# A change to a kernel

A Trainium2 kernel in raw Bass. Each change is traced through the code before it is run; then its result is given, and at the end why.

## The inputs

From the reference program:

~~~python
D_MODEL = 2048
BATCH = 1
SEQ = 512
DEPTH = 1
HEAD_DIM = 64
N_MIX_HEADS = D_MODEL // HEAD_DIM
MIX_WIDTH = N_MIX_HEADS * HEAD_DIM
A_HEADS = N_MIX_HEADS // 4
A_KV_HEADS = 2
A_WINDOW = 128
A_BLOCK = 128
B_HEADS = N_MIX_HEADS // 4
MOBA_BLOCK = 256
MOBA_TOPK = 3
MOBA_Q_CHUNK = 32
C_HEADS = N_MIX_HEADS - A_HEADS - B_HEADS
C_PATTERNS = ((128, 1), (512, 4), (2048, 16))
MEM_LEN = 256
X_HEADS = 4
X_HEAD_DIM = 128
X_WIDTH = X_HEADS * X_HEAD_DIM
D_FF = -(-8 * D_MODEL // (3 * 256)) * 256
EPS = 1e-5
SPLIT_WIDTHS = (A_HEADS * HEAD_DIM, A_KV_HEADS * HEAD_DIM, A_KV_HEADS * HEAD_DIM,
                B_HEADS * HEAD_DIM, B_HEADS * HEAD_DIM, B_HEADS * HEAD_DIM,
                C_HEADS * HEAD_DIM, C_HEADS * HEAD_DIM, C_HEADS * HEAD_DIM)
IN_WIDTH = sum(SPLIT_WIDTHS)
kernel_name = 'hybrid_swa_moba_dilated_trunk'
_drawn_inputs = setup_inputs
def setup_inputs(seed: int = 0) -> dict:
    key = jax.random.key(seed)
    ks = jax.random.split(key, 20)
    f32 = jnp.float32
    def w(k, fan_in, fan_out):
        return jax.random.normal(k, (DEPTH, fan_in, fan_out), f32) * fan_in ** -0.5
    def gain(k, n):
        return 1.0 + 0.02 * jax.random.normal(k, (DEPTH, n), f32)
    return {
        'x': jax.random.normal(ks[0], (BATCH, SEQ, D_MODEL), f32),
        'mem': jax.random.normal(ks[1], (BATCH, MEM_LEN, D_MODEL), f32),
        'norm_mix': gain(ks[2], D_MODEL),
        'w_in': w(ks[3], D_MODEL, IN_WIDTH),
        'sinks': 0.5 * jax.random.normal(ks[4], (DEPTH, A_HEADS), f32),
        'gain_a': gain(ks[5], A_HEADS * HEAD_DIM),
        'gain_b': gain(ks[6], B_HEADS * HEAD_DIM),
        'gain_c': gain(ks[7], C_HEADS * HEAD_DIM),
        'w_out': w(ks[8], MIX_WIDTH, D_MODEL),
        'norm_xattn': gain(ks[9], D_MODEL),
        'norm_mem': gain(ks[10], D_MODEL),
        'wq_x': w(ks[11], D_MODEL, X_WIDTH),
        'wk_x': w(ks[12], D_MODEL, X_WIDTH),
        'wv_x': w(ks[13], D_MODEL, X_WIDTH),
        'wo_x': w(ks[14], X_WIDTH, D_MODEL),
        'norm_ffn': gain(ks[15], D_MODEL),
        'w_gate': w(ks[16], D_MODEL, D_FF),
        'w_up': w(ks[17], D_MODEL, D_FF),
        'w_down': w(ks[18], D_FF, D_MODEL),
        'norm_final': 1.0 + 0.02 * jax.random.normal(ks[19], (D_MODEL,), f32),
    }
def setup_inputs(seed=0):
    import zlib
    import numpy as np
    out = dict(_drawn_inputs(seed))
    spreads = {}
    factors = {'sinks': 4.393,
     'gain_a': 7.423,
     'gain_b': 7.189,
     'gain_c': 5.29,
     'norm_xattn': 8.0,
     'norm_mem': 8.0,
     'norm_ffn': 4.946,
     'norm_final': 2.917}
    for name, (base, spread) in spreads.items():
        noise = np.random.default_rng([zlib.crc32(name.encode()), seed]).standard_normal(out[name].shape)
        drawn = base * np.exp(spread * noise) if base else spread * noise
        out[name] = __import__('jax').numpy.asarray(drawn.astype(out[name].dtype))
    for name, factor in factors.items():
        out[name] = (out[name] * factor).astype(out[name].dtype)
    return out
~~~

## The kernel

This version passes the check below. Parts that the changes do not touch are left out, as marked.

~~~python
from contextlib import ExitStack
import concourse.bass as bass
from concourse import mybir
F32 = mybir.dt.float32
F32R = mybir.dt.float32r
ACT = mybir.ActivationFunctionType
ALU = mybir.AluOpType
AX_X = mybir.AxisListType.X
P = 128
SEQ = 512
D_MODEL = 2048
KT = D_MODEL // P
TB = SEQ // P
HEAD_DIM = 64
# ... lines 15 to 19 left out
UT = 8
NJ = 4
CH = 4
# ... lines 23 to 25 left out
LOWEST = -3.0e38
B_PAIRS, C_PAIRS, A_PAIRS = 4, 8, 4
BC_PAIRS = B_PAIRS + C_PAIRS
PAIRS = BC_PAIRS + A_PAIRS
MIX_SCALE = HEAD_DIM ** -0.5
# ... lines 31 to 33 left out
Q_KA = Q_BC + BC_PAIRS
Q_VA = Q_KA + 1
Q_QA = Q_VA + 1
Q_OUT = Q_QA + 1
# ... lines 38 to 42 left out
G_MIX, G_OUT, G_X, G_MEM, G_FFN, G_FIN = (KT * n for n in range(6))
N_GAINS = 6 * KT
S_X, S_B, S_C, S_A, S_H1, S_MEM, S_H2, S_FIN = range(1, 9)
R_X, R_XCOL, R_B, R_C, R_A, R_H1, R_MEM, R_MEMCOL, R_H2, R_FIN = range(1, 11)
SLOT_X, SLOT_B, SLOT_C, SLOT_A, SLOT_H1, SLOT_MEM, SLOT_H2, SLOT_FIN = 0, 1, 0, 1, 0, 1, 0, 1
# ... lines 48 to 50 left out
        self.rows, self.cols, self.banks = rows, cols, banks
# ... lines 52 to 56 left out
    cols={0: (0, 0, 2), 1: (256, 1, 2), 2: (512, 2, 2), 3: (768, 3, 1)}, banks=2)
CAUSAL = Layout(
    rows=[(3, 0, 512, 0, 0), (2, 0, 384, 512, 128), (0, 0, 128, 896, 384), (1, 0, 256, 1024, 256)],
    cols={0: (0, 0, 4), 1: (512, 1, 3), 3: (896, 3, 1), 2: (1024, 2, 2)}, banks=3)
E_COLS = 1280
def build(nc, xT, memT, stream, gains, sinks, bias_table, identity, outT):
    with ExitStack() as ctx:
        def sb(stack, name, shape, dt=F32):
            return stack.enter_context(nc.sbuf_tensor(name, shape, dt))
        def sem(name):
            return ctx.enter_context(nc.semaphore(name))
        w_raw = sb(ctx, "w_raw", [P, NJ, UT * P])
        w_hi = sb(ctx, "w_hi", [P, NJ, UT * P], F32R)
        w_lo = sb(ctx, "w_lo", [P, NJ, UT * P], F32R)
        act_hi = sb(ctx, "act_hi", [P, KT, SEQ], F32R)
        act_lo = sb(ctx, "act_lo", [P, KT, SEQ], F32R)
        rstd = sb(ctx, "rstd", [P, SEQ])
        root = sb(ctx, "root", [P, SEQ])
        square_sum = sb(ctx, "square_sum", [P, 2, SEQ])
        squares = sb(ctx, "squares", [P, 2, SEQ])
        proj_raw = sb(ctx, "proj_raw", [P, SEQ])
        ident = sb(ctx, "ident", [P, P], F32R)
# ... lines 79 to 84 left out
        rstd_col = small[:, 5:9]
# ... lines 86 to 93 left out
        with ExitStack() as mixing:
# ... lines 95 to 102 left out
            v_hi = sb(mixing, "v_hi", [P, TB, P], F32R)
            v_lo = sb(mixing, "v_lo", [P, TB, P], F32R)
            bias = sb(mixing, "bias", [P, 2, SEQ])
            vo = sb(mixing, "vo", [P, PAIRS, SEQ])
# ... lines 107 to 131 left out
        ps = ctx.enter_context(nc.psum_tensor("ps", [P, 8, SEQ], F32))
# ... lines 133 to 135 left out
        w_used = [sem(f"w_used{j}") for j in range(NJ)]
# ... lines 137 to 140 left out
        x_again_landed = sem("x_again_landed")
        mem_landed = sem("mem_landed")
        bias_landed = [sem(f"bias_landed{n}") for n in range(2)]
# ... lines 144 to 151 stand in the diff
        out_squared = sem("out_squared")
        out_square_added = sem("out_square_added")
        norm_summed = sem("norm_summed")
        norm_root = sem("norm_root")
        norm_ready = sem("norm_ready")
        v_copied = sem("v_copied")
        v_hi_done = sem("v_hi_done")
        v_lo_done = sem("v_lo_done")
        proj_raw_done = sem("proj_raw_done")
# ... lines 161 to 166 stand in the diff
        scored = [[sem(f"scored{n}_{b}") for b in range(3)] for n in range(2)]
        max_taken = sem("max_taken")
# ... lines 169 to 175 left out
        turned = [[sem(f"turned{n}_{b}") for b in range(3)] for n in range(2)]
# ... lines 177 to 179 left out
        out_copied = [sem(f"out_copied{n}") for n in range(2)]
# ... lines 181 to 211 left out
        def passed(eng, semaphore, count):
            if not isinstance(count, int) or count > 0:
                eng.wait_ge(semaphore, count)
# ... lines 215 to 219 left out
        def k_event(pair):
            return 2 * min(pair, BC_PAIRS) + 1 if isinstance(pair, int) else 2 * pair + 1
        def q_event(pair):
            return BC_PAIRS + pair + 2 if isinstance(pair, int) and pair > BC_PAIRS else 2 * pair + 2
        def fill_quad(pair):
            return pair + (Q_BC + 1)
        def at(pair, n):
            return isinstance(pair, int) and pair == n
# ... lines 228 to 232 left out
        def head_bank(n, b):
            return 2 + 3 * n + b
# ... lines 235 to 249 left out
        def _(pool):
# ... lines 251 to 253 left out
            def load_bias(pair):
                for n in range(2):
                    if not isinstance(pair, int) or pair > 0:
                        pool.wait_ge(neg_ready[n], pair)
                    pool.dma_start(bias[:, n, :], bias_table[bass.ds(pair * 2 + n, 1)].rearrange("a p n -> (a p) n"))\
                        .then_inc(bias_landed[n], 16)
# ... lines 260 to 263 left out
            def add_squares(base, slot, width):
                for k in range(KT):
# ... lines 266 to 268 left out
                    nc.gpsimd.tensor_tensor(square_sum[:, slot, :width], square_sum[:, slot, :width],
                                            squares[:, k % 2, :width], ALU.add).then_inc(square_added, 1)
# ... lines 271 to 274 left out
            def add_out_squares(slot, pair):
                for n in range(2):
                    pool.wait_ge(out_copied[n], pair + 1)
                passed(pool, out_square_added, pair)
                nc.gpsimd.tensor_tensor(squares[:, 0, :], one(vo, pair), one(vo, pair), ALU.mult).then_inc(out_squared, 1)
                pool.wait_ge(out_squared, pair + 1)
                nc.gpsimd.tensor_tensor(square_sum[:, slot, :], square_sum[:, slot, :], squares[:, 0, :],
                                        ALU.add).then_inc(out_square_added, 1)
            load_bias(1)
            add_out_squares(SLOT_B, 0)
            with pool.Fori(1, B_PAIRS) as pair:
                load_bias(pair + 1)
                add_out_squares(SLOT_B, pair)
            clear_sum(SLOT_C, S_X, 2)
# ... lines 289 to 297 stand in the diff
            pool.wait_ge(act_lo_done, 2 * KT)
            pool.dma_start(mem_raw[:, :, :], memT.rearrange("(k p) n -> p k n", p=P)).then_inc(mem_landed, 16)
            clear_sum(SLOT_H1, S_C, 4)
# ... lines 301 to 307 left out
            pool.wait_ge(norm_ready, R_FIN)
            for n in range(KT):
                if out_engine[n] == 1:
                    pool.wait_ge(gained, n + 1)
                    nc.gpsimd.tensor_tensor(h[:, n, :], h[:, n, :], rstd[:, :], ALU.mult).then_inc(out_ready[1], 1)
        @block.scalar
        def _(act):
# ... lines 315 to 320 left out
            act.dma_start(proj_raw[:, 0:P], identity).then_inc(tables_landed, 16)
            def split(q, j):
                act.wait_ge(w_landed[j], q * 16 + 16)
                passed(act, w_used[j], q)
                nc.scalar.activation(w_hi[:, j, :], w_raw[:, j, :], ACT.Copy).then_inc(w_hi_done[j], 1)
            def scaled_hi(k, src, column):
                nc.scalar.activation(one(act_hi, k), src, ACT.Copy, scale=gain_col(column, k)).then_inc(act_hi_done, 1)
            def gain_col(column, k):
                if isinstance(k, int):
                    return gain[:, column + k:column + k + 1]
                return gain[:, bass.ds(k + column, 1)]
# ... lines 332 to 340 stand in the diff
                    act.wait_ge(proj_raw_done, k_event(pair))
                    nc.scalar.activation(k_twice[rows_of(n), n, :], proj_raw[rows_of(n), :], ACT.Copy)\
                        .then_inc(proj_hi_done[n], 1)
                for n in range(2):
                    last = nc.scalar.activation(k_twice[rows_of(1 - n), n, :], proj_raw[rows_of(n), :], ACT.Copy)
                last.then_inc(k_doubled, 1)
            def q_hi(pair):
                for n in range(2):
# ... lines 349 to 356 stand in the diff
                act.wait_ge(x_landed[u], 16)
                for k in (2 * u, 2 * u + 1):
# ... lines 359 to 362 left out
            nc.scalar.activation(ident[:, :], proj_raw[:, 0:P], ACT.Copy).then_inc(ident_set, 1)
            for u in range(2 * NJ, NJ * (Q_BC + 1) + 3):
# ... lines 365 to 368 left out
                if u < NJ * Q_BC + NJ and u % 8 == 3:
                    group = u // 8 - 1
                    act.wait_ge(w_used[3], 2 * group + 2)
                    act.wait_ge(norm_ready, R_XCOL)
                    for b in range(TB):
                        slots = vo[:, NJ * group:NJ * (group + 1), b * P:(b + 1) * P]
                        nc.scalar.activation(slots, ps[:, 4 * (group % 2) + b, :].rearrange("p (s n) -> p s n", n=P),
                                             ACT.Copy, scale=rstd_col[:, b:b + 1]).then_inc(v_copied, 1)
                if u == NJ * Q_BC + 5:
                    k_hi(0)
            q_hi(0)
            def stage_v(pair):
                if at(pair, 0):
                    act.wait_ge(v_copied, 3 * TB)
                else:
                    own_wait(act, pair)
                    act.wait_ge(mixed[1], pair)
# ... lines 386 to 397 stand in the diff
                    nc.scalar.activation(sink_exp[n], sink_arg[n], ACT.Exp)
                for i, _, w, c, _ in layout(pair).rows:
                    last = nc.scalar.activation(probs[n][:, c:c + w], probs[n][:, c:c + w], ACT.Exp,
                                                bias=neg_max[n][:, i:i + 1], accum_out=row_sum[n][:, i:i + 1])
                last.then_inc(exp_done[n], 1)
# ... lines 403 to 409 stand in the diff
                for i, _, w, c, _ in lay.rows:
                    last = nc.scalar.activation(probs_hi[:, c:c + w], probs[n][:, c:c + w], ACT.Copy,
                                                scale=row_inv[n][:, i:i + 1])
                last.then_inc(probs_hi_done[n], 1)
            def turned_hi(n, pair, lay=None):
                lay = lay or layout(pair)
                for b in range(lay.banks):
                    act.wait_ge(turned[n][b], pair + 1)
                    w = lay.widths[b]
                    nc.scalar.activation(probsT_hi[:, b * SEQ:b * SEQ + w], ps[:, head_bank(n, b), :w], ACT.Copy)\
                        .then_inc(pT_hi_done[n][b], 1)
            def copy_out(n, pair):
                own_wait(act, pair)
                act.wait_ge(mixed[n], pair + 1)
                rows = rows_of(n)
                dst = vo[rows, pair, :] if isinstance(pair, int) else \
# ... lines 426 to 493 stand in the diff
            def square_h(count, n):
                act.wait_ge(square_added, count - 1)
                nc.scalar.activation(squares[:, n % 2, :], h[:, n, :], ACT.Square).then_inc(squared, 1)
# ... lines 497 to 504 stand in the diff
                    own_wait(act, g)
                    act.wait_ge(h_added, g * 2 + (m + 1))
# ... lines 507 to 513 stand in the diff
                    act.wait_ge(w_used[k % NJ], Q_MEM + k // NJ)
                nc.scalar.activation(mem_hi[:, k % 4, :], mem_raw[:, k, :], ACT.Copy,
                                     scale=gain_col(G_MEM, k)).then_inc(mem_hi_done, 1)
# ... lines 517 to 519 left out
            out_quad(KT // 2 - 1, (0, 1, 2))
            act.wait_ge(w_used[3], Q_MEM)
# ... lines 522 to 529 left out
            def x_query_hi(n):
                act.wait_ge(xq_raw_done, n + 1)
                nc.scalar.activation(xq_hi[:, :], proj_raw[:, :], ACT.Copy).then_inc(xq_hi_done, 1)
# ... lines 533 to 538 left out
            for b in range(MB):
                nc.scalar.activation(vm_hi[:, b, :], ps[:, 6 + b, :], ACT.Copy,
                                     scale=rstd_col[:, b:b + 1]).then_inc(vm_hi_done, 1)
# ... lines 542 to 615 left out
        def _(dve):
            def split(q, j):
                dve.wait_ge(w_hi_done[j], q + 1)
                nc.vector.tensor_tensor(w_lo[:, j, :], w_raw[:, j, :], w_hi[:, j, :].bitcast(F32), ALU.subtract)\
                    .then_inc(w_lo_done[j], 1)
            def scaled_lo(event, k, src, column):
                dve.wait_ge(act_hi_done, event)
# ... lines 623 to 625 left out
            def invert(event, dst, src):
                dve.wait_ge(norm_root, event)
                nc.vector.reciprocal(dst, src).then_inc(norm_ready, 1)
# ... lines 629 to 634 left out
            def stage_v(pair):
                dve.wait_ge(v_hi_done, pair + 1)
                nc.vector.tensor_tensor(v_lo[:, :, :].rearrange("p b n -> p (b n)"), one(vo, pair),
                                        v_hi[:, :, :].rearrange("p b n -> p (b n)").bitcast(F32), ALU.subtract)\
# ... lines 639 to 657 stand in the diff
                                            k_twice[rows_of(n), n, :].bitcast(F32), ALU.subtract)\
                        .then_inc(proj_lo_done[n], 1)
# ... lines 660 to 666 stand in the diff
                                            q_both[rows_of(n), n, :].bitcast(F32), ALU.subtract)\
                        .then_inc(proj_lo_done[n], 1)
            for u in range(2 * NJ, NJ * (Q_BC + 1) + 3):
                split(u // NJ, u % NJ)
                if u == 9:
                    invert(R_X, rstd[:, :], root[:, :])
                    invert(R_XCOL, rstd_col, root_col)
                    dve.wait_ge(norm_ready, R_X)
# ... lines 675 to 677 left out
            def maxima(n, pair, with_sink):
                lay = layout(pair)
                landed = in_register(dve, pair * 16 + 16)
                count = in_register(dve, pair + 1)
                bank = -1
                col = 2 * (pair - BC_PAIRS) + n if with_sink else 0
                for m, (i, _, w, c, bias_at) in enumerate(lay.rows):
                    if c // SEQ != bank:
                        bank = c // SEQ
# ... lines 687 to 690 left out
                    first = sink[:, col:col + 1] if with_sink else LOWEST
# ... lines 692 to 701 left out
            def invert_sums(n, pair, with_sink):
                dve.wait_ge(exp_done[n], pair + 1)
                if with_sink:
                    nc.vector.tensor_tensor(row_sum[n], row_sum[n], sink_exp[n], ALU.add).then_inc(sink_added, 1)
                    dve.wait_ge(sink_added, 2 * (pair - BC_PAIRS) + n + 1)
                nc.vector.reciprocal(row_inv[n], row_sum[n]).then_inc(inv_done[n], 1)
            def normalized_lo(n, pair):
                dve.wait_ge(probs_hi_done[n], pair + 1)
                for i, _, w, c, _ in layout(pair).rows:
                    last = nc.vector.scalar_tensor_tensor(probs_lo[:, c:c + w], probs[n][:, c:c + w], row_inv[n][:, i:i + 1],
                                                          probs_hi[:, c:c + w].bitcast(F32), ALU.mult, ALU.subtract)
                last.then_inc(probs_lo_done[n], 1)
            def turned_lo(n, pair, lay=None):
                lay = lay or layout(pair)
                for b in range(lay.banks):
                    dve.wait_ge(pT_hi_done[n][b], pair + 1)
                    w = lay.widths[b]
# ... lines 719 to 802 stand in the diff
                nc.vector.scalar_tensor_tensor(mem_lo[:, k % 4, :], mem_raw[:, k, :], gain[:, G_MEM + k:G_MEM + k + 1],
                                               mem_hi[:, k % 4, :].bitcast(F32), ALU.mult, ALU.subtract)\
# ... lines 805 to 807 left out
            out_quad(KT // 2 - 1, (0, 1))
            for k in range(KT):
# ... lines 810 to 813 left out
                if k == 7:
                    invert(R_H1, rstd[:, :], root[:, :])
                    dve.wait_ge(norm_ready, R_H1)
            def x_query_raw(n):
                dve.wait_ge(w_used[2 * (n % 2) + 1], Q_XQ + n // 2 + 1)
# ... lines 819 to 946 left out
        def _(pe):
            def product(out, l_hi, l_lo, r_hi, r_lo, start, stop, **more):
                nc.tensor.matmul(out, l_hi, r_hi, start=start, stop=False, **more)
                nc.tensor.matmul(out, l_hi, r_lo, start=False, stop=False, **more)
                return nc.tensor.matmul(out, l_lo, r_hi, start=False, stop=stop, **more)
            def unit_ready(q, j):
                pe.wait_ge(w_lo_done[j], q + 1)
# ... lines 954 to 965 left out
            def sum_squares(sums, bank, width=SEQ, cols=None):
                last = nc.tensor.matmul(ps[:, bank, :width], ones[:, :], sums, start=True, stop=True)
                if cols:
                    col_bank, first, blocks = cols
                    for b in range(blocks):
                        last = nc.tensor.matmul(ps[:, col_bank, first + b:first + b + 1], sums[:, b * P:(b + 1) * P],
                                                ones[:, 0:1], start=True, stop=True)
                last.then_inc(norm_summed, 1)
            for group in range(3):
# ... lines 975 to 978 left out
                for u in range(2 * NJ):
# ... lines 980 to 985 left out
                    for b in range(TB):
                        for t in range(2):
# ... lines 988 to 990 left out
                            tok = slice(b * P, (b + 1) * P)
                            cols = slice(t * SEQ, (t + 1) * SEQ)
# ... lines 993 to 1000 left out
            def scores(n, pair, lay):
# ... lines 1002 to 1004 left out
                for m, (i, first_key, w, c, _) in enumerate(lay.rows):
# ... lines 1006 to 1008 left out
                    tok = slice(i * P, (i + 1) * P)
# ... lines 1010 to 1015 left out
            def turn(n, pair, lay):
# ... lines 1017 to 1025 left out
                for x, (dst, src) in enumerate(blocks):
# ... lines 1027 to 1030 left out
                    if x == len(blocks) - 1 or blocks[x + 1][0] // SEQ != b:
                        last.then_inc(turned[n][b], 1)
            def mix(n, pair, lay):
                out = ps[:, head_bank(n, 2), :]
                if lay.banks < 3:
                    pe.wait_ge(out_copied[n], pair)
                    if pair == BC_PAIRS:
                        pe.wait_ge(norm_root, (R_B, R_C)[n])
                for b in reversed(range(lay.banks)):
                    pe.wait_ge(pT_lo_done[n][b], pair + 1)
                order = sorted(lay.cols)
                for j in order:
                    c, i0, count = lay.cols[j]
                    w = count * P
                    last = product(out[:, i0 * P:i0 * P + w], v_hi[:, j, :], v_lo[:, j, :],
# ... lines 1046 to 1130 stand in the diff
                    pe.wait_ge(h_added, KT)
                    pe.wait_ge(square_added, 2 * KT)
                    sum_squares(square_sum[:, SLOT_H1, :], 0)
                unit_ready(Q_MEM + k // NJ, j)
                pe.wait_ge(mem_lo_done, k + 1)
                m = k % 4
                for n in range(X_HEADS):
                    cols = slice(n * P, (n + 1) * P)
                    product(ps[:, 2 + n, :MEM_LEN], w_hi[:, j, cols], w_lo[:, j, cols], mem_hi[:, m, :], mem_lo[:, m, :],
                            k == 0, k == KT - 1)
                for b in range(MB):
                    tok = slice(b * P, (b + 1) * P)
                    last = product(ps[:, 6 + b, :], mem_hi[:, m, tok], mem_lo[:, m, tok], w_hi[:, j, X_HEADS * P:],
                                   w_lo[:, j, X_HEADS * P:], k == 0, k == KT - 1)
                last.then_inc(w_used[j], 1)
            def x_query(n, halves=(0, 1)):
                if n == 1:
                    pe.wait_ge(norm_root, R_MEMCOL)
# ... lines 1149 to 1152 left out
            def x_scores(n):
                pe.wait_ge(xq_lo_done, n + 1)
                pe.wait_ge(km_lo_done, X_HEADS)
                for i in range(TB):
                    tok = slice(i * P, (i + 1) * P)
# ... lines 1158 to 1167 left out
            def x_mix(n):
# ... lines 1169 to 1172 left out
                cols = slice(n * P, (n + 1) * P)
# ... lines 1174 to 1194 left out
            def narrow_quads(q, r_hi, r_lo, slot, added):
                for u in range(2 * NJ):
# ... lines 1197 to 1199 left out
                    for m in range(2):
                        for k in range(CH):
                            cols = slice((m * CH + k) * P, (m * CH + k + 1) * P)
# ... lines 1203 to 1254 left out
        return np.concatenate(parts, axis=1)
# ... lines 1256 to 1258 left out
    at, parts = 0, []
# ... lines 1260 to 1262 left out
    qa, ka, va, qb, kb, vb, qc, kc, vc = parts
    heads = [x for p in range(A_PAIRS) for x in (p, p + A_PAIRS)]
    qa = qa.reshape(D_MODEL, 2 * A_PAIRS, HEAD_DIM)[:, heads].reshape(D_MODEL, a_w)
    units = []
# ... lines 1267 to 1324 left out
~~~

## The check

Each version is built for the chip and then run in the instruction-level simulator with its race detector on. The run must end, and the outputs must be finite and agree with the reference within bounds. A version can fail by a data race, a semaphore race, a deadlock, NaN or inf, wrong values, a read of memory that it has not written, or a refusal by the build. The simulator fills memory that was never written with NaN and refuses most reads of bytes that still belong to an earlier tile.

## Change 1, to the kernel above

~~~diff
--- before.py
+++ after.py
@@ -144,8 +144,9 @@
         consts_set = sem("consts_set")
         act_hi_done = sem("act_hi_done")
         act_lo_done = sem("act_lo_done")
-        out_scaled = sem("out_scaled")
+        out_scaled_a = sem("out_scaled_a")
         out_scaled_b = sem("out_scaled_b")
+        out_scaled_c = sem("out_scaled_c")
         squared = sem("squared")
         square_added = sem("square_added")
         square_sum_clear = sem("square_sum_clear")
@@ -161,6 +162,8 @@
         proj_hi_done = [sem(f"proj_hi_done{n}") for n in range(2)]
         proj_lo_done = [sem(f"proj_lo_done{n}") for n in range(2)]
         k_doubled = sem("k_doubled")
+        va_raw_done = sem("va_raw_done")
+        va_turned = sem("va_turned")
         xq_raw_done = sem("xq_raw_done")
         xq_hi_done = sem("xq_hi_done")
         xq_lo_done = sem("xq_lo_done")
@@ -289,9 +292,16 @@
             with pool.Fori(B_PAIRS, BC_PAIRS) as pair:
                 load_bias(pair + 1)
                 add_out_squares(SLOT_C, pair)
+            load_bias(BC_PAIRS + 1)
             clear_sum(SLOT_A, S_B, 3)
+            def scale_outs(done, event, inverse, first, count):
+                pool.wait_ge(norm_ready, event)
+                for t in range(first, first + count):
+                    nc.gpsimd.tensor_tensor(vo[:, t, :], vo[:, t, :], inverse, ALU.mult).then_inc(done, 1)
+            scale_outs(out_scaled_b, R_B, root[:, :], 0, B_PAIRS)
+            scale_outs(out_scaled_c, R_C, squares[:, 1, :], B_PAIRS, C_PAIRS)
             for pair in range(BC_PAIRS, PAIRS):
-                if pair + 1 < PAIRS:
+                if BC_PAIRS < pair < PAIRS - 1:
                     load_bias(pair + 1)
                 add_out_squares(SLOT_A, pair)
             pool.dma_start(h[:, :, :], xT.rearrange("(k p) n -> p k n", p=P)).then_inc(x_again_landed, 16)
@@ -332,9 +342,9 @@
             def square(count, src, width=SEQ):
                 passed(act, square_added, count - 1)
                 nc.scalar.activation(squares[:, count % 2, :width], src, ACT.Square).then_inc(squared, 1)
-            def take_root(summed, event, dst, src, n_features):
+            def take_root(summed, event, dst, src, n_features, inverted=None):
                 act.wait_ge(norm_summed, summed)
-                passed(act, norm_ready, event - 1)
+                passed(act, norm_ready, event - 1 if inverted is None else inverted)
                 nc.scalar.activation(dst, src, ACT.Sqrt, bias=eps, scale=1.0 / n_features).then_inc(norm_root, 1)
             def k_hi(pair):
                 for n in range(2):
@@ -349,8 +359,6 @@
                     act.wait_ge(proj_raw_done, q_event(pair))
                     nc.scalar.activation(q_both[rows_of(n), n, :], proj_raw[rows_of(n), :], ACT.Copy)\
                         .then_inc(proj_hi_done[n], 1)
-            def turn_count(pair, b):
-                return pair + 1
             act.wait_ge(gains_landed, 16)
             for u in range(2 * NJ):
                 split(u // NJ, u % NJ)
@@ -386,12 +394,10 @@
                 nc.scalar.activation(v_hi[:, :, :].rearrange("p b n -> p (b n)"), one(vo, pair), ACT.Copy)\
                     .then_inc(v_hi_done, 1)
             def stage_va():
-                act.wait_ge(w_used[1], Q_VA + 1)
+                act.wait_ge(va_turned, 1)
                 act.wait_ge(mixed[1], BC_PAIRS)
-                for b in range(TB):
-                    last = nc.scalar.activation(v_hi[:, b, :], ps[:, 1, b * P:(b + 1) * P], ACT.Copy,
-                                                scale=rstd_col[:, b:b + 1])
-                last.then_inc(v_hi_done, 1)
+                nc.scalar.activation(v_hi[:, :, :].rearrange("p b n -> p (b n)"), ps[:, 1, :], ACT.Copy)\
+                    .then_inc(v_hi_done, 1)
             def exponentials(n, pair, with_sink):
                 act.wait_ge(neg_ready[n], pair + 1)
                 if with_sink:
@@ -403,7 +409,7 @@
             def normalized_hi(n, pair):
                 lay = layout(pair)
                 if n == 1:
-                    act.wait_ge(turned[0][lay.banks - 1], turn_count(pair, lay.banks - 1))
+                    act.wait_ge(turned[0][lay.banks - 1], pair + 1)
                 else:
                     passed(act, turned[1][1], pair)
                 act.wait_ge(inv_done[n], pair + 1)
@@ -426,68 +432,75 @@
                     vo[rows, bass.ds(pair, 1), :].rearrange("p a n -> p (a n)")
                 nc.scalar.activation(dst, ps[rows, head_bank(n, 2), :], ACT.Copy).then_inc(out_copied[n], 1)
             def out_hi(t):
-                if C_PAIRS <= t < BC_PAIRS:
+                if t < C_PAIRS:
+                    act.wait_ge(out_scaled_c, t + 1)
+                elif t < BC_PAIRS:
                     act.wait_ge(out_scaled_b, t - C_PAIRS + 1)
                 else:
-                    act.wait_ge(out_scaled, t + 1 if t < C_PAIRS else t + 1 - B_PAIRS)
+                    act.wait_ge(out_scaled_a, t - BC_PAIRS + 1)
                 scaled_hi(t, vo[:, OUT_ORDER[t], :], G_OUT)
             def cycle(pair):
                 f = fill_quad(pair)
-                first, a = at(pair, 0), isinstance(pair, int) and pair >= BC_PAIRS
-                before = pair - 1
-                if not first:
-                    turned_hi(1, before)
-                    copy_out(1, before)
-                if not a:
-                    stage_v(pair)
-                exponentials(0, pair, a)
+                if not at(pair, 0):
+                    turned_hi(1, pair - 1)
+                    copy_out(1, pair - 1)
+                stage_v(pair)
+                exponentials(0, pair, False)
                 normalized_hi(0, pair)
-                if not (at(pair, PAIRS - 1) or at(pair, PAIRS - 2)):
-                    split(Q_QA if at(pair, BC_PAIRS + 1) else f, 3)
-                exponentials(1, pair, a)
-                if not a or pair == BC_PAIRS:
-                    split(f + 1, 0)
-                    split(f + 1, 1)
-                    if a:
-                        stage_va()
-                        take_root(S_B, R_B, root[:, :], ps[:, 4, :], B_PAIRS * P)
-                    else:
-                        k_hi(pair + 1)
-                    turned_hi(0, pair)
-                    normalized_hi(1, pair)
-                    split(f + 1, 2)
+                split(f, 3)
+                exponentials(1, pair, False)
+                split(f + 1, 0)
+                split(f + 1, 1)
+                turned_hi(0, pair)
+                normalized_hi(1, pair)
+                k_hi(pair + 1)
+                split(f + 1, 2)
+                copy_out(0, pair)
+                q_hi(pair + 1)
+            def last_cycle(m):
+                pair = BC_PAIRS + m
+                turned_hi(1, pair - 1)
+                for t in {2: range(4), 3: range(C_PAIRS, BC_PAIRS)}.get(m, ()):
+                    if t % 4 == 0:
+                        act.wait_ge(w_used[2 if t < UT else 3], Q_QA + 1)
+                    out_hi(t)
+                copy_out(1, pair - 1)
+                exponentials(0, pair, True)
+                normalized_hi(0, pair)
+                if m < 2:
+                    split(Q_VA + m, 3)
+                if m == 2:
+                    for t in range(4, C_PAIRS):
+                        out_hi(t)
+                exponentials(1, pair, True)
+                if m == 0:
+                    take_root(S_B, R_B, root[:, :], ps[:, 4, :], B_PAIRS * P)
+                    take_root(S_C, R_C, squares[:, 1, :], ps[:, 7, :], C_PAIRS * P, R_B - 1)
+                early, late = ((Q_QA, 0), (Q_OUT, 0), (Q_OUT, 2), (Q_OUT + 1, 0))[m], \
+                    ((Q_QA, 1), (Q_OUT, 1), (Q_OUT, 3), (Q_OUT + 1, 1))[m]
+                split(*early)
+                turned_hi(0, pair)
+                if m == 0:
+                    stage_va()
+                normalized_hi(1, pair)
+                if m == 0:
+                    split(*late)
+                    split(Q_QA, 2)
                     copy_out(0, pair)
-                    if a:
-                        act.wait_ge(out_scaled_b, B_PAIRS)
-                        take_root(S_C, R_C, root[:, :], ps[:, 7, :], C_PAIRS * P)
                     q_hi(pair + 1)
-                elif pair < PAIRS - 1:
-                    j = 2 * (pair - BC_PAIRS - 1)
-                    split(Q_OUT, j)
-                    turned_hi(0, pair)
-                    normalized_hi(1, pair)
-                    split(Q_OUT, j + 1)
-                    q_hi(pair + 1)
+                else:
+                    if m < 3:
+                        q_hi(pair + 1)
                     copy_out(0, pair)
-                else:
-                    for t in range(4):
-                        out_hi(t)
-                    turned_hi(0, pair)
-                    normalized_hi(1, pair)
-                    for t in range(4, 8):
-                        out_hi(t)
-                    split(Q_OUT + 1, 0)
-                    copy_out(0, pair)
-                    split(Q_OUT + 1, 1)
+                    split(*late)
             cycle(0)
             with act.Fori(1, BC_PAIRS) as pair:
                 cycle(pair)
-            for pair in range(BC_PAIRS, PAIRS):
-                cycle(pair)
+            for m in range(A_PAIRS):
+                last_cycle(m)
             turned_hi(1, PAIRS - 1)
             copy_out(1, PAIRS - 1)
-            for t in range(C_PAIRS, BC_PAIRS):
-                out_hi(t)
+            act.wait_ge(out_scaled_b, B_PAIRS)
             take_root(S_A, R_A, root[:, :], ps[:, 5, :], A_PAIRS * P)
             for t in range(BC_PAIRS, PAIRS):
                 out_hi(t)
@@ -497,8 +510,7 @@
             def out_quad(g, units):
                 q = g + (Q_OUT + 1)
                 for j in units:
-                    if j < 3:
-                        split(q, j)
+                    split(q, j)
                 for m in range(2):
                     if m:
                         split(q, 3)
@@ -507,7 +519,10 @@
                     act.wait_ge(square_added, g * 2 + (KT + m - 1))
                     nc.scalar.activation(squares[:, m, :], one(h, g * 2 + m), ACT.Square).then_inc(squared, 1)
             out_quad(0, (2,))
-            with act.Fori(1, KT // 2 - 1) as g:
+            for j in range(2):
+                split(Q_OUT + 2, j)
+            out_quad(1, (2,))
+            with act.Fori(2, KT // 2 - 1) as g:
                 out_quad(g, (0, 1, 2))
             def mem_part(k):
                 if k >= 4:
@@ -639,19 +654,17 @@
                     .then_inc(v_lo_done, 1)
             def stage_va():
                 dve.wait_ge(v_hi_done, BC_PAIRS + 1)
-                for b in range(TB):
-                    last = nc.vector.scalar_tensor_tensor(v_lo[:, b, :], ps[:, 1, b * P:(b + 1) * P], rstd_col[:, b:b + 1],
-                                                          v_hi[:, b, :].bitcast(F32), ALU.mult, ALU.subtract)
-                last.then_inc(v_lo_done, 1)
+                nc.vector.tensor_tensor(v_lo[:, :, :].rearrange("p b n -> p (b n)"), ps[:, 1, :],
+                                        v_hi[:, :, :].rearrange("p b n -> p (b n)").bitcast(F32), ALU.subtract)\
+                    .then_inc(v_lo_done, 1)
             def proj_scaled(event, q, j, bank, scale):
                 dve.wait_ge(w_used[j], q + 1)
                 for n in range(2):
                     passed(dve, proj_lo_done[n], event - 1)
-                nc.vector.scalar_tensor_tensor(proj_raw[:, :], ps[:, bank, :], scale, rstd[:, :], ALU.mult, ALU.mult)\
-                    .then_inc(proj_raw_done, 1)
+                return nc.vector.scalar_tensor_tensor(proj_raw[:, :], ps[:, bank, :], scale, rstd[:, :], ALU.mult, ALU.mult)
             def key(pair, q, bank=1):
                 e = k_event(pair)
-                proj_scaled(e, q, 1, bank, 1.0)
+                proj_scaled(e, q, 1, bank, 1.0).then_inc(proj_raw_done, 1)
                 for n in range(2):
                     dve.wait_ge(proj_hi_done[n], e)
                     nc.vector.tensor_tensor(k_lo[rows_of(n), :], proj_raw[rows_of(n), :],
@@ -660,7 +673,7 @@
             def query(pair, q, j=3, bank=0):
                 e = q_event(pair)
                 dve.wait_ge(k_doubled, min(pair, BC_PAIRS) + 1 if isinstance(pair, int) else pair + 1)
-                proj_scaled(e, q, j, bank, MIX_SCALE)
+                proj_scaled(e, q, j, bank, MIX_SCALE).then_inc(proj_raw_done, 1)
                 for n in range(2):
                     dve.wait_ge(proj_hi_done[n], e)
                     nc.vector.tensor_tensor(q_both[rows_of(1 - n), n, :], proj_raw[rows_of(n), :],
@@ -719,84 +732,86 @@
                     nc.vector.tensor_tensor(probsT_lo[:, b * SEQ:b * SEQ + w], ps[:, head_bank(n, b), :w],
                                             probsT_hi[:, b * SEQ:b * SEQ + w].bitcast(F32), ALU.subtract)\
                         .then_inc(pT_lo_done[n][b], 1)
-            def scale_outs(event, done, first, count):
-                dve.wait_ge(norm_root, event)
-                nc.vector.reciprocal(root[:, :], root[:, :]).then_inc(norm_ready, 1)
-                dve.wait_ge(norm_ready, event)
-                for t in range(first, first + count):
-                    nc.vector.tensor_tensor(vo[:, t, :], vo[:, t, :], root[:, :], ALU.mult).then_inc(done, 1)
             def out_lo(t):
                 scaled_lo(KT + t + 1, t, vo[:, OUT_ORDER[t], :], G_OUT)
             def cycle(pair):
                 f = fill_quad(pair)
-                first, a = at(pair, 0), isinstance(pair, int) and pair >= BC_PAIRS
-                if not first:
+                if not at(pair, 0):
                     turned_lo(1, pair - 1)
-                maxima(0, pair, a)
-                if not a:
-                    stage_v(pair)
-                maxima(1, pair, a)
-                invert_sums(0, pair, a)
+                maxima(0, pair, False)
+                stage_v(pair)
+                maxima(1, pair, False)
+                invert_sums(0, pair, False)
                 normalized_lo(0, pair)
-                if not (at(pair, PAIRS - 1) or at(pair, PAIRS - 2)):
-                    split(Q_QA if at(pair, BC_PAIRS + 1) else f, 3)
-                invert_sums(1, pair, a)
-                if not a or pair == BC_PAIRS:
-                    split(f + 1, 0)
-                    split(f + 1, 1)
-                    if a:
-                        stage_va()
-                    else:
-                        key(pair + 1, f)
-                    turned_lo(0, pair)
-                    normalized_lo(1, pair)
-                    split(f + 1, 2)
-                    if a:
-                        scale_outs(R_B, out_scaled_b, 0, B_PAIRS)
-                    query(pair + 1, f)
-                elif pair < PAIRS - 1:
-                    j = 2 * (pair - BC_PAIRS - 1)
-                    split(Q_OUT, j)
-                    turned_lo(0, pair)
-                    normalized_lo(1, pair)
-                    split(Q_OUT, j + 1)
-                    query(pair + 1, Q_QA, j + 1, BC_PAIRS + 2 - pair)
-                    if pair == BC_PAIRS + 1:
-                        scale_outs(R_C, out_scaled, B_PAIRS, C_PAIRS)
+                split(f, 3)
+                invert_sums(1, pair, False)
+                split(f + 1, 0)
+                split(f + 1, 1)
+                turned_lo(0, pair)
+                normalized_lo(1, pair)
+                key(pair + 1, f)
+                split(f + 1, 2)
+                query(pair + 1, f)
+            def last_cycle(m):
+                pair = BC_PAIRS + m
+                turned_lo(1, pair - 1)
+                for t in {2: range(4), 3: range(C_PAIRS, BC_PAIRS)}.get(m, ()):
+                    out_lo(t)
+                maxima(0, pair, True)
+                maxima(1, pair, True)
+                invert_sums(0, pair, True)
+                normalized_lo(0, pair)
+                if m < 2:
+                    split(Q_VA + m, 3)
+                if m == 2:
+                    for t in range(4, C_PAIRS):
+                        out_lo(t)
+                invert_sums(1, pair, True)
+                if m == 0:
+                    proj_scaled(q_event(pair) + 1, Q_VA, 1, 1, 1.0).then_inc(va_raw_done, 1)
+                early, late = ((Q_QA, 0), (Q_OUT, 0), (Q_OUT, 2), (Q_OUT + 1, 0))[m], \
+                    ((Q_QA, 1), (Q_OUT, 1), (Q_OUT, 3), (Q_OUT + 1, 1))[m]
+                split(*early)
+                turned_lo(0, pair)
+                if m == 0:
+                    stage_va()
+                normalized_lo(1, pair)
+                if m == 0:
+                    invert(R_B, root[:, :], root[:, :])
+                    invert(R_C, squares[:, 1, :], squares[:, 1, :])
+                    split(*late)
+                    split(Q_QA, 2)
+                    query(pair + 1, Q_VA)
                 else:
-                    for t in range(4):
-                        out_lo(t)
-                    turned_lo(0, pair)
-                    normalized_lo(1, pair)
-                    for t in range(4, 8):
-                        out_lo(t)
-                    split(Q_OUT + 1, 0)
-                    split(Q_OUT + 1, 1)
+                    if m < 3:
+                        query(pair + 1, Q_QA, 2 * m - 1, 2 - m)
+                    split(*late)
             cycle(0)
             with dve.Fori(1, BC_PAIRS) as pair:
                 cycle(pair)
-            for pair in range(BC_PAIRS, PAIRS):
-                cycle(pair)
+            for m in range(A_PAIRS):
+                last_cycle(m)
             turned_lo(1, PAIRS - 1)
-            for t in range(C_PAIRS, BC_PAIRS):
-                out_lo(t)
-            dve.wait_ge(out_scaled, C_PAIRS)
-            scale_outs(R_A, out_scaled, BC_PAIRS, A_PAIRS)
+            invert(R_A, root[:, :], root[:, :])
+            dve.wait_ge(norm_ready, R_A)
+            for t in range(BC_PAIRS, PAIRS):
+                nc.vector.tensor_tensor(vo[:, t, :], vo[:, t, :], root[:, :], ALU.mult).then_inc(out_scaled_a, 1)
             for t in range(BC_PAIRS, PAIRS):
                 out_lo(t)
             def add_to_h(n, bank):
                 nc.vector.tensor_tensor(one(h, n), ps[:, bank, :], one(h, n), ALU.add).then_inc(h_added, 1)
             dve.wait_ge(x_again_landed, 16)
-            def out_quad(g, units):
+            def out_quad(g, units, banks=(0, 1)):
                 q = g + Q_OUT
                 for j in units:
                     split(q + 1, j)
                 for m in range(2):
                     dve.wait_ge(w_used[2 + m], q + 1)
-                    add_to_h(g * 2 + m, m)
+                    add_to_h(g * 2 + m, banks[m])
                     split(q + 1, 2 + m)
-            out_quad(0, ())
-            with dve.Fori(1, KT // 2 - 1) as g:
+            out_quad(0, (), (1, 0))
+            out_quad(1, (0, 1), (2, 3))
+            with dve.Fori(2, KT // 2 - 1) as g:
                 out_quad(g, (0, 1))
             def mem_part(k):
                 dve.wait_ge(mem_hi_done, k + 1)
@@ -1046,85 +1061,73 @@
                                    probsT_hi[:, c:c + w], probsT_lo[:, c:c + w], j == order[0], j == order[-1],
                                    skip_group_check=True)
                 last.then_inc(mixed[n], 1)
-            def attend(pair, fill, between=(None, None)):
+            def run(halves):
+                for q, j, bank, half, tiles, event in halves:
+                    feature_unit(q, j, bank, half, event, tiles)
+            def attend(pair, fill, before_turn=None, after_turn=None):
                 lay = layout(pair)
-                def run(part):
-                    for q, j, bank, half, tiles in fill[part]:
-                        feature_unit(q, j, bank, half, tiles=tiles)
-                run(0) if not callable(fill[0]) else fill[0]()
+                run(fill[0])
                 scores(0, pair, lay)
                 if not at(pair, 0):
                     mix(1, pair - 1, layout(pair - 1))
                 scores(1, pair, lay)
-                run(1) if not callable(fill[1]) else fill[1]()
-                if between[0]:
-                    between[0]()
+                run(fill[1])
+                if before_turn:
+                    before_turn()
                 turn(0, pair, lay)
-                run(2) if not callable(fill[2]) else fill[2]()
-                if between[1]:
-                    between[1]()
+                if after_turn:
+                    after_turn()
+                run(fill[2])
                 pe.wait_ge(v_lo_done, min(pair, BC_PAIRS) + 1 if isinstance(pair, int) else pair + 1)
                 mix(0, pair, lay)
-                run(3) if not callable(fill[3]) else fill[3]()
+                run(fill[3])
                 turn(1, pair, lay)
             FRONT, BACK = range(UT // 2), range(UT // 2, UT)
             def bc_fill(pair):
                 q = fill_quad(pair)
-                halves = [(q, j, 1 - j // 2, j % 2, tiles) for j in range(NJ) for tiles in (FRONT, BACK)]
+                halves = [(q, j, 1 - j // 2, j % 2, tiles, None) for j in range(NJ) for tiles in (FRONT, BACK)]
                 return halves[:1], halves[1:4], halves[4:6], halves[6:]
             attend(0, bc_fill(0))
             with pe.Fori(1, BC_PAIRS) as pair:
                 attend(pair, bc_fill(pair))
-            def va_part(parts):
-                def run():
-                    for u, tiles in parts:
-                        if tiles[0] == 0:
-                            unit_ready(Q_VA, u)
-                        for t in tiles:
-                            k = UT * u + t
-                            for b in range(TB):
-                                tok = slice(b * P, (b + 1) * P)
-                                cols = slice(t * P, (t + 1) * P)
-                                last = product(ps[:, 1, tok], act_hi[:, k, tok], act_lo[:, k, tok], w_hi[:, u, cols],
-                                               w_lo[:, u, cols], k == 0 and b == 0, k == KT - 1, skip_group_check=True)
-                        if tiles[-1] == UT - 1:
-                            last.then_inc(w_used[u], 1)
-                return run
-            def sum_outs(slot, pairs, bank):
-                def run():
-                    pe.wait_ge(out_square_added, pairs)
-                    pe.wait_ge(out_copied[bank // 7], BC_PAIRS)
-                    sum_squares(square_sum[:, slot, :], bank)
-                return run
-            def q_halves(q, j, bank):
-                return [(q, j + half, bank, half, tiles) for half in range(2) for tiles in (FRONT, BACK)]
-            halves = q_halves(Q_VA, 2, 0)
-            attend(BC_PAIRS, (va_part([(0, FRONT)]), va_part([(0, BACK), (1, FRONT), (1, BACK)]), halves[:2], halves[2:]),
-                   (sum_outs(SLOT_B, B_PAIRS, 4), sum_outs(SLOT_C, BC_PAIRS, 7)))
-            for pair in (BC_PAIRS + 1, BC_PAIRS + 2):
-                m = pair - BC_PAIRS - 1
-                halves = q_halves(Q_QA, 2 * m, 1 - m)
-                attend(pair, (halves[:1], halves[1:3], halves[3:], ()))
-            def out_part(*parts):
-                def run():
-                    for m, tiles in parts:
-                        feature_unit(Q_OUT, m, m, 0, KT, tiles)
-                return run
-            attend(PAIRS - 1, ((), out_part((0, FRONT), (1, FRONT)), out_part((0, BACK)), out_part((1, BACK))))
+            def turn_va():
+                pe.wait_ge(va_raw_done, 1)
+                for b in range(TB):
+                    last = nc.tensor.transpose(ps[:, 1, b * P:(b + 1) * P], proj_raw[:, b * P:(b + 1) * P],
+                                               ident[:, :].bitcast(F32))
+                last.then_inc(va_turned, 1)
+            def sum_outs():
+                for slot, count, n in ((SLOT_B, B_PAIRS, 0), (SLOT_C, BC_PAIRS, 1)):
+                    pe.wait_ge(out_square_added, count)
+                    pe.wait_ge(out_copied[n], BC_PAIRS)
+                    sum_squares(square_sum[:, slot, :], head_bank(n, 2))
+            def halves_of(q, j, bank, half, event=None):
+                return [(q, j, bank, half, tiles, event) for tiles in (FRONT, BACK)]
+            va = halves_of(Q_VA, 0, 1, 0) + halves_of(Q_VA, 1, 1, 1)
+            attend(BC_PAIRS, (va[:1], va[1:], halves_of(Q_VA, 2, 0, 0), halves_of(Q_VA, 3, 0, 1)), sum_outs, turn_va)
+            q2 = halves_of(Q_QA, 0, 1, 0) + halves_of(Q_QA, 1, 1, 1)
+            q3 = halves_of(Q_QA, 2, 0, 0) + halves_of(Q_QA, 3, 0, 1)
+            attend(BC_PAIRS + 1, (q2[:1], q2[1:3], q2[3:] + q3[:1], q3[1:2]))
+            over_c = [halves_of(Q_OUT, m, 1 - m, 0, KT) for m in range(2)]
+            over_ba = [halves_of(Q_OUT, 2 + m, 1 - m, 1, KT) for m in range(2)]
+            attend(BC_PAIRS + 2, (q3[2:3], q3[3:] + over_c[0][:1], over_c[0][1:], ()))
+            pe.wait_ge(proj_raw_done, q_event(PAIRS - 1))
+            attend(PAIRS - 1, (over_c[1][:1], over_c[1][1:] + over_ba[0][:1], over_ba[1][:1], ()))
             mix(1, PAIRS - 1, WINDOWED)
-            def out_quad(g):
-                q = g + Q_OUT
+            feature_unit(Q_OUT + 1, 0, 2, 0)
+            pe.wait_ge(out_square_added, PAIRS)
+            sum_squares(square_sum[:, SLOT_A, :], 5)
+            feature_unit(Q_OUT + 1, 1, 3, 0)
+            for m in range(2):
+                run([over_ba[m][1]])
+            for m in range(2):
+                feature_unit(Q_OUT + 1, 2 + m, 2 + m, 1)
+            with pe.Fori(2, KT // 2) as g:
                 for half in range(2):
                     for m in range(2):
                         if half == 0:
                             pe.wait_ge(h_added, g * 2 + (m - 1))
-                        feature_unit(q, 2 * half + m, m, half)
-            pe.wait_ge(out_square_added, PAIRS)
-            sum_squares(square_sum[:, SLOT_A, :], 5)
-            for m in range(2):
-                feature_unit(Q_OUT, 2 + m, m, 1, KT)
-            with pe.Fori(1, KT // 2) as g:
-                out_quad(g)
+                        feature_unit(g + Q_OUT, 2 * half + m, m, half)
             for k in range(KT):
                 j = k % NJ
                 if k == NJ:
~~~

### Trace

1. Hunks in order.
 - `out_scaled` splits into `out_scaled_a` and `out_scaled_c`. `va_raw_done` and `va_turned` are new.
 - Pool: `load_bias(13)` moves ahead of the clear of SLOT_A. `vo` scaling for B and C moves to Pool, with inverses in `root` and `squares[:, 1, :]`.
 - ACT: `take_root` gets `inverted`, `turn_count` goes, `stage_va` reads transposed bank 1, and `out_hi` waits on the new names. In `cycle`, `k_hi(pair + 1)` moves behind `normalized_hi(1, pair)`. `last_cycle` and the call `out_quad(1, (2,))` are new.
 - DVE: `stage_va` becomes a plain subtract, and `proj_scaled` returns its instruction. In `cycle`, `key(pair + 1, f)` moves behind `normalized_lo(1, pair)`. `last_cycle` and `out_quad` banks (1,0), (2,3) are new.
 - PE: `va` becomes feature units in bank 1, `turn_va` and a merged `sum_outs` are new, the fills of pairs 12 to 15 change, and quad 1 of the output uses banks 2 and 3.

2. C inverse in `squares[:, 1, :]`. Question: does another user overlap it? `add_out_squares` uses only `squares[:, 0, :]`. ACT writes half 1 after `norm_summed` 3, long after the x sums. DVE inverts after `norm_root` 4, and Pool reads after `norm_ready` 4. The next writer is ACT's Square in `out_quad`, and ACT has already passed `out_scaled_c` 8 in `out_hi(7)`. Closed by that wait.

3. Counters of the norms. `take_root(S_B, R_B)` waits `norm_summed` 2 and `norm_ready` 2. The C root waits `norm_summed` 3 and again `norm_ready` 2, so it does not need the B inverse. DVE then raises `norm_ready` to 3 and 4. `take_root(S_A, R_A)` rewrites `root` after `norm_ready` 4 and `out_scaled_b` 4, and Pool's reads of `root` raise the latter. No clash.

4. Can `sum_outs` hang? PE waits `out_square_added` 4 and 12 and both `out_copied` 12. Pool adds pair 11 before `load_bias(13)`, and ACT makes `copy_out(1, 11)` before its roots. `load_bias(13)` needs `neg_ready` 13 from the maxima of pair 12, whose scores PE issued before `sum_outs`. Banks 4 and 7 are rewritten by the mixes only after `norm_root` 3 and 4. No cycle.

5. The `va` path. `q_event(12)` = 26, so event 27 waits `proj_lo_done` 26, then DVE reads bank 1 and writes `proj_raw` as [feature, token] times `rstd`. PE waits `va_raw_done` 1 and transposes four [128,128] fp32 blocks into bank 1. The output is in the input dtype, which the Trainium skill (PSUM) permits for a transpose. ACT waits `va_turned`, and DVE waits `v_hi_done` 13. The next write of `proj_raw`, `query(13)`, follows on DVE, so it comes after `va_turned`. Event 27 is reused by `q_event(13)` = 12+13+2 = 27, and since `va` raised neither `proj_raw_done` nor `proj_lo_done`, the counts fit.

6. Banks 0 and 1 in the last pairs. `q2` starts in bank 1 after `mix(0, 12)` waited `v_lo_done` 13, so `stage_va` is finished. `over_c[0]` enters bank 1 after the scores of pair 14, which need its query. `over_c[1]` enters bank 0 after `pe.wait_ge(proj_raw_done, q_event(PAIRS - 1))`, i.e. 29. At these three starts the bank is free when rewritten.

7. The moved `key`. Question: what keeps PE from rewriting bank 1 before DVE has read it? Take p = 5, f = `fill_quad(5)`.
 - PE in `attend(5)`: bank 1 gets units 0 and 1 of quad f (`1 - j // 2` = 1 for j = 0, 1), finished in `fill[1]` with `w_used[1]` = f+1. Then come `turn(0, 5)`, unit 2 in bank 0, `mix(0, 5)`, unit 3, `turn(1, 5)`.
 - PE in `attend(6)`: `run(fill[0])` is the first thing, and `halves[:1]` is unit 0 FRONT of quad f+1 in bank 1, ahead of `scores(0, 6)`.
 - DVE in `cycle(5)`: `split(f + 1, 0)`, `split(f + 1, 1)`, `turned_lo(0, 5)`, `normalized_lo(1, 5)`, and only now `key(6, f)`, whose `proj_scaled` reads `ps[:, 1, :]`.

8. Waits that PE passes up to the write. The unit wait is `w_lo_done[0]` ≥ f+2, raised by `split(f + 1, 0)`, ahead of `key`. `mix(0, 5)` needs `pT_lo_done[0]`, from `turned_lo(0, 5)`, ahead of `key`. `turn(1, 5)` consumes `probs_lo`, signalled by `normalized_lo(1, 5)`, also ahead of `key` now. Units 2 and 3 of quad f were split still earlier. The DVE steps behind `key`, namely `split(f + 1, 2)` and `query(6)`, are first needed by PE at `scores(0, 6)` or later, after the write.

9. The old order was `split`, `split`, `key`, `turned_lo(0)`, `normalized_lo(1)`. There the signal of `normalized_lo(1)` came from an instruction behind the bank 1 read, and behind the `proj_hi_done` waits inside `key`, so `turn(1, 5)` protected the bank. The moved lines remove that edge. ACT gives none: `k_hi(6)` also moved behind `normalized_hi(1)`, and PE needs nothing later from ACT before the write.

10. Could a hidden line close it? The body of `feature_unit` and the head of `turn` are left out. The printed calls guard a bank outside it: `h_added` before the output units, `proj_raw_done` before pair 15. Its arguments carry unit, bank, half, activation event and tiles, with no pair count. No printed line orders the read.

11. First trip: pair 0's DVE `cycle(0)` reads bank 1 in `key(1)` while `attend(1)` may rewrite it. The last trip, `cycle(11)` with `key(12)`, meets `va[:1]` of pair 12 in bank 1, also before its scores. Every trip is exposed. In time, only the transposes of `turn(1)` stand between. The Trainium skill (PSUM) says that a TensorE write and a VectorE read of one bank at once is a collision, so bank 1 needs a semaphore.

12. Output quads, briefly: `h0` comes from bank 1, `h1` from bank 0, and quad 1 from banks 2 and 3. Both head-0 banks are drained, since `mix(0, 15)` waited `pT_lo_done[0]`. The loop at g = 2 waits `h_added` 3 and 4, past both reads. Sound.

13. Weighing: counts, banks and buffers of the new last pairs hold, apart from the start of `va[:1]` in bank 1. The steady-state loop loses the only printed edge from DVE's `key` read of bank 1 to PE's next write there, from the first cycle on. The forecast is an unordered PSUM access, unless an omitted line restores the edge.

Verdict before the run: it fails with a data race (chance of passing: 19 in 100).

### Result

The version failed with a data race.

~~~text
PsumBankConflict: PSUM bank conflict (core 0): PE WRITE(ps) and the earlier DVE READ(ps) both use PSUM bank 1, partitions 0-31, and nothing orders them: the earlier instruction is DVE instruction #91 and engine PE is only synchronized with DVE instructions through #90.
Prior Instruction I-2065 : DVE TensorScalarPtr wait:S[proj_lo_done1]>=2 out=[dt.float32@proj_raw_set:[[512, 128], [1, 512]]] in=[dt.float32@ps_set+512:[[4096, 128], [1, 512]], 1, dt.float32@rstd_set:[[512, 128], [1, 512]]] op0=AluOpType.mult reverse0=False op1=AluOpType.mult reverse1=False apply_transpose=False is_tensor_scalar_addr=False is_scalar_tensor_tensor=True is_tensor_tensor_scan=False negate_second_output=False  update:S[proj_raw_done]++1
Current Instruction I-4109 :  PE Matmult wait:S[w_lo_done0]>=R[PE_tmp_4106] out=[dt.float32@ps_set+512:[[4096, 128], [1, 512]]] in=[dt.float32r@act_hi_set:[[8192, 128], [1, 512]], dt.float32r@w_hi_set:[[4096, 128], [1, 128]]] start_tensor_calc=True stop_tensor_calc=False tile_size=(128, 128) tile_position=(0, 0) 
~~~

## Trying a fix

Steps 7 to 11 found it. `proj_lo_done1` ≥ 2 marks I-2065 (DVE #91) as `key(1, f)`, event 3. I-4109 is the next trip's bank 1 matmul, waiting only on `w_lo_done0`, so PE knows DVE through #90. PE needs `proj_raw_done` at `k_event(pair)`.

~~~diff
--- before.py
+++ after.py
@@ -1067,4 +1067,6 @@
             def attend(pair, fill, before_turn=None, after_turn=None):
                 lay = layout(pair)
+                if not at(pair, 0):
+                    pe.wait_ge(proj_raw_done, k_event(pair))
                 run(fill[0])
                 scores(0, pair, lay)
~~~

The bank 1 read raises `proj_raw_done` to 2 * pair + 1, which PE now awaits before `run(fill[0])` in every trip and for pair 12. That `key` needs nothing that PE issues after the wait, so no cycle arises; later pairs ask for 25, already reached. Later increments follow on DVE. A hidden second fault in the rewritten last pairs is the main risk; their printed counts agree. Chance of passing: 84 in 100.

The patched version passed the check.

The run confirms that this one wait orders the bank 1 read before PE's next write there and brings no deadlock; it was not run on a chip. That is a cure, since the reading instruction raises the awaited count. The next trip's first half unit again comes after the read in `key`, as in the order before change 1. One inference of the try is inexact: the wait on `w_lo_done0` does not by itself bring PE to #90, since `split(f + 1, 0)` stands ahead of `normalized_lo(1, 0)` on DVE; #90 fits a wait in `turn(1, 0)`, whose head is left out. From pair 13 on, the wait asks again for 25, already awaited at pair 12, and adds nothing.

## Why change 1 failed

The rule: when DVE reads a PSUM bank and quadrant that PE rewrites, PE needs a wait, before that write, for a count that the read, or a compute instruction or drain behind it, raises, directly or through a chain of waits on other engines. The message reports that PE had none. Before the change `turned_lo(0)` and `normalized_lo(1)` stood behind `key`, and their signals covered the read. A chip is exposed too: by the Trainium skill (PSUM) an overlapping TensorE write and VectorE read of one bank and quadrant collide with wrong data, and an earlier write would replace the key projection.

The trace in hindsight. The forecast of a data race was right, and steps 7 to 9 decided it. One claim is wrong: step 13 takes the edge of step 9 for the only printed one, though the wait of `turn(1, 5)` stands in left-out lines. In the old order `turned_lo(0)` also stood behind `key`, so the printed wait of `mix(0, 5)` on `pT_lo_done[0]` was a second edge beside the `turn(1, 5)` of step 9. The change removed both, so the verdict stands. Step 11 named the first trip, where the fault showed. Step 8's use of `turn(1, 5)` rested on the left-out head of `turn`, and the failing run agrees with it. Step 10's doubt about hidden lines of `feature_unit` is settled: nothing there orders the read. The trace named no second fault, and the patched version showed none.

To carry over. When a PSUM read is moved later on its engine, list the signals that the next writer of that bank waits for and check that at least one is still raised by the read or by a compute instruction or drain behind it, directly or through a chain of waits on other engines.
